# A change to a kernel

A Trainium2 kernel in Tile. Each change is traced through the code before it is run; then its result is given, and at the end why.

## The inputs

From the reference program:

~~~python
D_MODEL = 1024
BATCH = 1
SEQ = 256
DEPTH = 2
CTX_LEN = 256
GRID_W = 64
HEAD_DIM = 64
ATTN_WIDTH = D_MODEL // 2
SGU_WIDTH = D_MODEL // 4
FOURIER_WIDTH = D_MODEL // 4
MIX_WIDTH = ATTN_WIDTH + SGU_WIDTH + FOURIER_WIDTH
N_Q_HEADS = ATTN_WIDTH // HEAD_DIM
N_KV_HEADS = N_Q_HEADS // 4
KV_WIDTH = N_KV_HEADS * HEAD_DIM
SGU_HEAD_DIM = 64
N_SGU_HEADS = SGU_WIDTH // SGU_HEAD_DIM
FOURIER_GROUP_DIM = 64
N_FOURIER_GROUPS = FOURIER_WIDTH // FOURIER_GROUP_DIM
IN_WIDTH = ATTN_WIDTH + 2 * KV_WIDTH + 2 * SGU_WIDTH + FOURIER_WIDTH
Q_END = ATTN_WIDTH
K_END = Q_END + KV_WIDTH
V_END = K_END + KV_WIDTH
U_END = V_END + SGU_WIDTH
G_END = U_END + SGU_WIDTH
WINDOW = 128
BLOCK = 128
CHUNK = 128
D_FF = 4 * D_MODEL
ROPE_THETA = 10000.0
EPS = 1e-6
NEG_INF = -1e30
DEPTH_2 = 1
PLE_DIM = 256
LRU_WIDTH = D_MODEL
LRU_BLOCKS = 8
LRU_BLOCK = LRU_WIDTH // LRU_BLOCKS
CONV_WIDTH = 4
LRU_C = 8.0
LRU_A_MIN = 0.9
LRU_A_MAX = 0.999
GLA_HEADS = 4
GLA_RANK = 16
GLA_TAU = 16.0
def setup_inputs(seed=0):
    out = dict(first_inputs(seed))
    for name, value in second_inputs(seed + 1).items():
        if name != "x":
            out[name + "_2"] = value
    return out
def setup_inputs(seed=0):
    import zlib
    import numpy as np
    out = dict(_drawn_inputs(seed))
    spreads = {}
    factors = {'sink': 8.0,
     'b_sgu': 7.235,
     'g_sgu': 36.945,
     'ln2_g_2': 8.696,
     'ln2_b_2': 8.138,
     'w_ple_gate_2': 23.648,
     'b_ple_gate_2': 200.0,
     'p_2': 5.972,
     'w_ple_2': 5.931}
    for name, (base, spread) in spreads.items():
        noise = np.random.default_rng([zlib.crc32(name.encode()), seed]).standard_normal(out[name].shape)
        drawn = base * np.exp(spread * noise) if base else spread * noise
        out[name] = __import__('jax').numpy.asarray(drawn.astype(out[name].dtype))
    for name, factor in factors.items():
        out[name] = (out[name] * factor).astype(out[name].dtype)
    return out
~~~

## The kernel

This version passes the check below. Parts that the changes do not touch are left out, as marked.

~~~python
import math
from contextlib import ExitStack
import numpy as np
import concourse.bass as bass
import concourse.tile as tile
from concourse import mybir
from concourse._compat import with_exitstack
F32 = mybir.dt.float32
F32R = mybir.dt.float32r
U8 = mybir.dt.uint8
U32 = mybir.dt.uint32
I32 = mybir.dt.int32
AF = mybir.ActivationFunctionType
ALU = mybir.AluOpType
AX = mybir.AxisListType
PSUM = bass.MemoryType.PSUM
P = 128
D = 1024
S = 256
T = 512
KC = 8
NE = 32
CAP = 64
EPS = 1e-6
EPS5 = 1e-5
ALPHA = 2.0 ** 0.25
XS = (256, 512, 1)
CS = (0, 256, 0)
# ... lines 29 to 96 left out
def layout(i):
    A = {}
# ... lines 99 to 145 left out
    A["b_up"] = np.ascontiguousarray(i["b_up_2"][0].reshape(NE, 4, 512).transpose(1, 0, 2).reshape(P, 512))
# ... lines 147 to 149 left out
    A["w_ple"] = np.ascontiguousarray(i["w_ple_2"][0].reshape(2, P, D).transpose(1, 0, 2))
# ... lines 151 to 153 left out
def bcast(ap, parts):
    return bass.AP(tensor=ap.tensor, offset=ap.offset, ap=[[0, parts]] + list(ap.ap))
class Emit:
    def __init__(self, tc, A, out, cap=CAP):
        self.tc, self.nc, self.A, self.out, self.cap = tc, tc.nc, A, out, cap
        self.flip = 0
    def run(self):
        with ExitStack() as top:
# ... lines 162 to 164 left out
            self.cst = top.enter_context(tc.tile_pool(name="cst", bufs=1, side="left"))
            with ExitStack() as sx:
                self.xp = sx.enter_context(tc.tile_pool(name="xp", bufs=1, side="left"))
                self.load_consts()
                with ExitStack() as s1:
                    self.work_pools(s1, "1", "left")
                    self.c1 = s1.enter_context(tc.tile_pool(name="c1", bufs=1, side="left"))
                    self.hp = s1.enter_context(tc.tile_pool(name="hp", bufs=2, side="left"))
                    self.block1()
                self.keep = top.enter_context(tc.tile_pool(name="keep", bufs=1, side="right"))
                self.h1 = self.keep.tile([P, 2, D], F32, name="h1")
                s2 = ExitStack()
                self.work_pools(s2, "2", "right")
                self.late = s2.enter_context(tc.tile_pool(name="late", bufs=1, side="right"))
                with ExitStack() as s3:
                    self.b2 = s3.enter_context(tc.tile_pool(name="b2", bufs=1, side="left"))
# ... lines 181 to 183 left out
            s2.close()
            self.ring(top, "w3", 2, "left")
            with ExitStack() as s4:
                self.moe(s4, (self.w_up(0), self.w_dn(0)))
    def ring(self, st, name, n, side):
        pool = st.enter_context(self.tc.tile_pool(name=name, bufs=n, side=side))
        self.rings += [pool] * n
        self.turn = len(self.rings) - n
    def work_pools(self, st, tag, side):
# ... lines 193 to 202 stand in the diff
        self.xT = self.xp.tile([P, KC, T], F32, tag="x", name="xT")
        self.cc = self.const("cc", [P, KC, 2])
        self.ident = self.const("ident", [P, P])
        self.prm = self.const("prm", [P, NPRM])
        self.ones = cst.tile([P, P], F32, name="ones")
        nc.vector.memset(self.ones, 1.0)
        self.nhalf = cst.tile([P, 1], F32, name="nhalf")
        nc.vector.memset(self.nhalf, -0.5)
# ... lines 211 to 228 stand in the diff
        o, w = PRM[name]
        n = n or w
        return self.prm[:, o + l * n:o + l * n + n]
    def mm(self, out, lhsT, rhs, start=True, stop=True):
        self.nc.tensor.matmul(out, lhsT, rhs, start=start, stop=stop)
    def tr(self, out, in_):
        k = in_.shape[0]
        self.nc.tensor.transpose(out, in_, self.ident[:k, :k])
    def add(self, out, a, b):
        self.flip ^= 1
        (self.nc.vector if self.flip else self.nc.gpsimd).tensor_add(out, a, b)
    def bank(self, tag="mm", bufs=None, shape=(P, 512)):
        return self.ps.tile(list(shape), F32, tag=tag, name=tag, bufs=bufs)
    def aux(self):
        return self.bank("aux", 3)
    def slot(self):
        pool = self.rings[self.turn % len(self.rings)]
        self.turn += 1
        return pool.tile([P, 2048], F32, tag="raw", name="raw")
    def load(self, src):
        raw = self.slot()
        dst = raw
        if len(src.shape) == 3:
            dst = raw.rearrange("p (a b) -> p a b", a=src.shape[1])
        self.nc.sync.dma_start(dst, src)
        return raw
    def weight(self, src, cut):
        raw = self.load(src).rearrange("p (k n) -> p k n", n=src.shape[2])
        k, n = src.shape[1:]
        out = []
        for j in range(2):
            r = raw[:, j * k // 2:(j + 1) * k // 2, :] if cut == 0 else raw[:, :, j * n // 2:(j + 1) * n // 2]
            shape = [P] + list(r.shape[1:])
            hi = self.wh.tile(shape, F32R, tag="whi", name="whi")
            lo = self.wh.tile(shape, F32R, tag="wlo", name="wlo")
            self.nc.scalar.activation(hi, r, AF.Copy)
# ... lines 265 to 267 left out
    def split(self, f, hi, lo):
        self.nc.scalar.activation(hi, f, AF.Copy)
        self.nc.gpsimd.tensor_sub(lo, f, hi.bitcast(F32))
    def gemm_t(self, out, w, m, h, c0, c1, ks=range(KC), first=True, last=True):
        (wh, wl), (hh, hl) = w, h
        ks = list(ks)
        for i, k in enumerate(ks):
# ... lines 275 to 277 left out
            self.mm(out, b, hh[:, k, c0:c1], False, last and i == len(ks) - 1)
    def gemm_r(self, out, w, h, t0):
        hh, hl = h
        nk = w[0][0].shape[1]
# ... lines 282 to 289 left out
    def htiles(self, n=T):
# ... lines 291 to 295 left out
    def rstd(self, parts, n, scale, eps):
        return self.spread(self.rcol(parts, n, scale, eps), n)
    def rcol(self, parts, n, scale, eps):
        nc = self.nc
        nt = n // P
        pa = self.aux()
# ... lines 302 to 304 left out
        r = self.tm.tile([P, 4], F32, tag="r", name="r", bufs=6)
        nc.vector.tensor_scalar(r[:, :nt], pa[:, :nt], scale, eps, op0=ALU.mult, op1=ALU.add)
        nc.gpsimd.tensor_tensor(r[:, :nt], r[:, :nt], self.nhalf.to_broadcast([P, nt]), op=ALU.pow)
        return r
    def spread(self, r, n):
        pb = self.aux()
        for t in range(n // P):
            self.tr(pb[:, t * P:t * P + P], r[:, t:t + 1].to_broadcast([P, P]))
        return pb
    def square(self, acc, src, n=2):
        nc = self.nc
        k = len(acc)
        if k < n:
            s = self.tm.tile([P, S], F32, tag="acc", name="sacc", bufs=3)
            nc.scalar.activation(s, src, AF.Square)
            acc.append(s)
            return
        q = self.tm.tile([P, S], F32, tag="sq", name="sq")
        nc.scalar.activation(q, src, AF.Square)
# ... lines 324 to 337 stand in the diff
            f = self.tm.tile([P, S], F32, tag="nf", name="nf")
            nc.vector.tensor_mul(t, self.xT[:, k, c0:c1], R[:, 0:S])
            nc.vector.tensor_scalar(f, t, g[:, k, r:r + 1], sh[:, k, r:r + 1], op0=ALU.mult, op1=ALU.add)
            self.split(f, hh[:, k, c0:c1], hl[:, k, c0:c1])
    def post(self, l, n, st, y, rc):
        nc = self.nc
        c0, c1, r = st
        gg = self.der[l][:, n]
        R = self.spread(rc, S)
        for k in range(KC):
            t = self.tm.tile([P, S], F32, tag="nt", name="nt")
            nc.vector.scalar_tensor_tensor(t, y[:, k, :], gg[:, k, r:r + 1], R[:, 0:S], op0=ALU.mult, op1=ALU.mult)
            self.add(self.xT[:, k, c0:c1], self.xT[:, k, c0:c1], t)
    def ada_setup(self):
        nc, cst = self.nc, self.c1
        sg = cst.tile([P, KC, 2], F32, name="sg")
        nc.scalar.activation(sg, self.cc, AF.Sigmoid)
        self.sil = cst.tile([P, KC, 32], F32, name="sil")
        nc.vector.memset(self.sil, 0.0)
# ... lines 357 to 383 stand in the diff
        gb = self.pr(name, 8, l)[:, :, None].to_broadcast([P, KC, 2])
        nc.vector.scalar_tensor_tensor(self.der[l][:, n], self.mod[l][:, 8 * sec:8 * sec + 8, :],
                                       1.0 if n < 2 else 0.0, gb, op0=ALU.add, op1=ALU.mult)
    def layer(self, l, h, streams):
        tc, nc, A = self.tc, self.nc, self.A
        with tc.tile_pool(name="mx%d" % l, bufs=1, side="left") as mx:
            m = {}
            for st in streams:
                m[st[2]] = self.ytile("mT")
# ... lines 393 to 395 left out
            for st in streams:
                merge(st)
                self.merge(l, m[st[2]], st, h)
                y, acc = self.ytile("yT"), []
                for c in range(4):
                    w = self.weight(A["w_out"][l, c], 1)
                    for j in range(2):
                        p = self.bank()[:, :S]
                        self.gemm_t(p, w[j], 0, h, st[0], st[1])
                        nc.scalar.activation(y[:, 2 * c + j, :], p, AF.Copy)
                        self.square(acc, y[:, 2 * c + j, :], 1)
                ys[st[2]] = y, self.rcol(acc[:1], S, 1.0 / D, EPS)
        self.ff(l, streams, ys)
    def mixers(self, l, mx, h, m, streams):
        nc, A = self.nc, self.A
        both = len(streams) == 2
        c0 = 0 if both else 256
        qT = mx.tile([P, 4, T], F32, name="qT")
        kT = mx.tile([P, T], F32, name="kT")
        vt = mx.tile([P, 4, P], F32, name="vt")
        uT = mx.tile([P, 2, T], F32, name="uT")
        gt = mx.tile([P, 4, 256], F32, name="gt")
        ft = mx.tile([P, 4, 256], F32, name="ft")
        ws = mx.tile([P, 4, P], F32, name="ws")
# ... lines 420 to 431 stand in the diff
            t1 = self.tm.tile([P, S], F32, tag="nt", name="rt")
            t2 = self.tm.tile([P, S], F32, tag="nf", name="rt2")
            nc.gpsimd.tensor_mul(t1, dst, self.rope[:, 0, :])
            nc.vector.tensor_mul(t2, pr[:, :256], self.rope[:, 1, :])
            nc.gpsimd.tensor_add(dst, t1, t2)
        def kv():
            w = self.weight(A["w_in"][l, 0], 1)
            p = self.bank()
            self.gemm_t(p, w[0], 0, h, 0, T)
            nc.scalar.activation(kT, p, AF.Copy)
            rope(kT[:, 256:512])
            p = self.bank()
            self.gemm_t(p, w[1], 0, h, 0, T)
            vT = self.tm.tile([P, T], F32, tag="ev", name="vT", bufs=1)
            nc.scalar.activation(vT, p, AF.Copy)
            pt = self.aux()
            for t in range(4):
                self.tr(pt[:, t * P:t * P + P], vT[:, t * P:t * P + P])
            nc.vector.tensor_copy(vt.rearrange("p a b -> p (a b)"), pt)
# ... lines 451 to 456 stand in the diff
                    nc.scalar.activation(qT[:, 2 * c + j, c0:T], p, AF.Copy)
# ... lines 458 to 492 stand in the diff
        return rest
    def attend(self, mx, t, qT, kT, vt, sk, am, m):
        nc = self.nc
        nk = 256 if t < 2 else 512
        nb = nk // P
        mT = m[t // 2]
        pT = po = None
        for g in range(4):
            ps = self.bank("sc", 1, (P, 2, 512))
            for kv in range(2):
                self.mm(ps[:, kv, :nk], qT[64 * kv:64 * kv + 64, g, t * P:t * P + P], kT[64 * kv:64 * kv + 64, 0:nk])
# ... lines 504 to 506 left out
            for kv in range(2):
                si = sk[:, 2 * g + kv:2 * g + kv + 1]
                if t < 2:
                    nc.vector.tensor_scalar(s[:, kv, :nk], ps[:, kv, :nk], 0.125, si, op0=ALU.mult, op1=ALU.max,
                                            accum_out=mm[:, kv:kv + 1])
                else:
                    nc.vector.tensor_tensor_reduce(out=s[:, kv, :nk], in0=ps[:, kv, :nk], in1=am[:, (384, 0)[t - 2]:(896, 512)[t - 2]],
# ... lines 514 to 516 left out
            nc.vector.tensor_sub(e, sk[:, 2 * g:2 * g + 2], mm)
# ... lines 518 to 527 left out
            for kv in range(2):
                pp = self.aux()
                for b in range(nb):
                    self.tr(pp[:, b * P:b * P + P], s[:, kv, b * P:b * P + P])
                dst = pT[:, 4 * kv:4 * kv + nb, g % 2, :]
                src = pp[:, :nk].rearrange("p (b q) -> p b q", b=nb)
                if kv == 0:
                    nc.scalar.activation(dst, src, AF.Copy)
                else:
                    nc.vector.tensor_copy(dst, src)
# ... lines 538 to 546 left out
    def sgu(self, mx, st, gt, uT, ws, bs, gs, mT):
# ... lines 548 to 556 left out
        nc.gpsimd.tensor_tensor(z, z, self.nhalf.to_broadcast([P, 8]), op=ALU.pow)
        g2 = g.rearrange("p t (h d) -> p (t h) d", d=64)
        nc.vector.tensor_mul(g2, g2, z[:, :, None].to_broadcast([P, 8, 64]))
        for hp in range(2):
            p = self.bank()[:, :S]
            for t in range(2):
                for q in range(2):
                    hd = 2 * hp + q
                    self.mm(p[64 * q:64 * q + 64, t * P:t * P + P], g[:, t, hd * 64:hd * 64 + 64], ws[:, hd, :])
            tmp = self.tm.tile([P, S], F32, tag="nt", name="st")
            nc.vector.scalar_tensor_tensor(tmp.rearrange("p (t q) -> p t q", t=2),
                                           p.rearrange("p (t q) -> p t q", t=2), gs[:, hp:hp + 1],
                                           bs[:, hp, None, :].to_broadcast([P, 2, P]), op0=ALU.mult, op1=ALU.add)
            nc.vector.tensor_mul(mT[:, 4 + hp, :], tmp, uT[:, hp, st[0]:st[1]])
    def fourier(self, st, ft, mT):
        nc = self.nc
        for c in range(2):
            p = self.bank()
            for t in range(2):
                self.mm(p, ft[:, st[0] // P + t, c * P:c * P + P], self.dft_s[:, t, :], t == 0, t == 1)
            a = self.tm.tile([P, T], F32, tag="ev", name="fa", bufs=1)
            nc.scalar.activation(a, p, AF.Copy)
            p2 = self.bank()[:, :S]
            self.mm(p2, self.dft_c[:, 0, :], a[:, 0:256], True, False)
            self.mm(p2, self.dft_c[:, 1, :], a[:, 256:512], False, True)
            nc.vector.tensor_copy(mT[:, 6 + c, :], p2)
    def merge(self, l, mT, st, h):
        nc = self.nc
        gm = self.pr("g_mix", 8, l)
        c0, c1, _ = st
        for (a, b) in ((4, 6), (6, 8), (0, 4)):
            acc = []
            for k in range(a, b):
                self.square(acc, mT[:, k, :])
            R = self.rstd(acc[:2], S, 1.0 / ((b - a) * P), EPS)
            for k in range(a, b):
                f = self.tm.tile([P, S], F32, tag="nf", name="nf")
                nc.vector.scalar_tensor_tensor(f, mT[:, k, :], gm[:, k:k + 1], R[:, 0:S], op0=ALU.mult, op1=ALU.mult)
                self.split(f, h[0][:, k, c0:c1], h[1][:, k, c0:c1])
    def ff(self, l, streams, ys):
        tc, nc, A = self.tc, self.nc, self.A
        NG = 8
        both = len(streams) == 2
        lo, hi = (0, T) if both else (256, T)
        with tc.tile_pool(name="ffp%d" % l, bufs=2, side="left") as fp:
            h = self.htiles()
            at = {}
            def atile(g):
                if g not in at:
                    at[g] = (fp.tile([P, 4, T], F32R, tag="ah", name="ah"),
                             fp.tile([P, 4, T], F32R, tag="al", name="al"))
                return at[g]
            def up(g, c0, c1):
                ah, al = atile(g)
# ... lines 611 to 616 stand in the diff
                        k = 2 * c + j
                        r = fp.tile([P, T], F32, tag="rl", name="rl")[:, :n]
                        f = fp.tile([P, T], F32, tag="rf", name="rf")[:, :n]
                        nc.scalar.activation(r, p, AF.Relu)
                        nc.vector.tensor_mul(f, r, r)
                        nc.scalar.activation(ah[:, k, c0:c1], r, AF.Square)
                        nc.gpsimd.tensor_sub(al[:, k, c0:c1], f, ah[:, k, c0:c1].bitcast(F32))
            yt = {}
            def down(g):
                a = at.pop(g)
                last = g == NG - 1
# ... lines 628 to 633 stand in the diff
                            self.gemm_t(p, w[i // 2], i % 2, a, c0, c1, ks=range(4))
                            for st in sts:
                                y, acc = yt[st[2]]
                                o = y[:, 4 * c + i, :]
                                q = p[:, st[0] - c0:st[1] - c0]
                                if g == 0:
                                    nc.scalar.activation(o, q, AF.Copy)
                                else:
                                    nc.vector.tensor_add(o, o, q)
                                if last:
                                    self.square(acc, o, 1)
            for st in streams:
                y, rc = ys[st[2]]
                self.post(l, 2, st, y, rc)
                self.pre(l, 1, st, h)
                if both:
                    up(0, st[0], st[1])
                    up(1, st[0], st[1])
            if not both:
# ... lines 653 to 668 stand in the diff
                self.post(l, 3, st, y, self.rcol(acc[:1], S, 1.0 / D, EPS))
                if both:
                    self.pre(1, 0, st, self.h)
    def block2(self):
        tc, nc, A, bp = self.tc, self.nc, self.A, self.b2
        sm = self.const("smask", [P, 2, S], pool=bp)
        wg = self.const("w_glr", [P, KC, 16], pool=bp)
        gw = bp.tile([16, 512], F32, tag="E", name="gw")
        nc.scalar.dma_start(gw, A["gla_w"])
        x = self.xT[:, :, 256:512]
        def b4(name, bufs=1):
            return bp.tile([P, 4, S], F32, tag=name, name=name, bufs=bufs)
# ... lines 681 to 684 left out
        def proj(evac, cnt):
            for c in range(cnt):
                w = self.weight(A["w_in2"][n[0]], 1)
                n[0] += 1
                for m in range(2):
                    p = self.bank()[:, :S]
# ... lines 691 to 693 left out
        proj(lambda m, p: nc.scalar.activation(q[:, m, :], p, AF.Copy, scale=128.0 ** -0.5), 2)
        pg = self.aux()
        for k in range(KC):
            self.mm(pg[:16, :S], wg[:, k, :], x[:, k, :], k == 0, k == KC - 1)
        gl = self.tm.tile([16, S], F32, tag="nt", name="gl")
        nc.scalar.activation(gl, pg[:16, :S], AF.Copy)
        for t in range(2):
            for c in range(2):
                p = self.aux()
                for b in range(4):
                    self.tr(p[:, b * P:b * P + P], x[:, 4 * c + b, t * P:t * P + P])
                nc.scalar.activation(self.h1[:, t, 512 * c:512 * c + 512], p, AF.Copy)
        u2 = self.xp.tile([P, 2, KC, S], F32, tag="x", name="u2")
        xc, ya = u2[:, 0], u2[:, 1]
        proj(lambda m, p: nc.scalar.activation(k_[:, m, :], p, AF.Copy), 2)
        b64, b128 = b4("b64"), b4("b128")
        zb, t1 = b4("Q", 2), b4("Q", 2)
        gb = self.pr("gla_b")
        pz = self.bank("sc", 1, (P, 4, S))
        for hd in range(4):
            self.mm(pz[:, hd, :], gw[:, hd * P:hd * P + P], gl)
# ... lines 715 to 719 left out
        for hd in range(4):
# ... lines 721 to 767 left out
    def block2_end(self):
        nc, A, lp = self.nc, self.A, self.late
        yh, yl = self.y2
        xt = self.h1
# ... lines 772 to 775 left out
        for nh in range(2):
            pt = [self.bank(), self.bank()]
# ... lines 778 to 815 left out
    def gla(self, b4, q, k, b64, b128, v):
        nc, bp = self.nc, self.b2
# ... lines 818 to 832 left out
        for n, L in enumerate((128,) + LEVELS):
# ... lines 834 to 849 left out
            Q, K = b4("Q", 2), b4("K", 2)
# ... lines 851 to 863 left out
        acc = b4("K", 2)
        for hd in range(4):
# ... lines 866 to 876 left out
        for hp in range(2):
            R = self.rstd([acc[:, 2 * hp:2 * hp + 2, :].rearrange("p a b -> p (a b)")], 512, 1.0 / 256, EPS5)
            for j in range(2):
                hd = 2 * hp + j
# ... lines 881 to 885 left out
    def lru(self, b4, lw, xc, ya):
        nc, tm = self.nc, self.tm
        lam = self.pr("lam")
        z = tm.tile([P, 64], F32, tag="ev", name="lam", bufs=1)
# ... lines 890 to 926 left out
    def router(self, bp, hT):
        nc, A = self.nc, self.A
        wr = self.const("w_router", [P, KC, NE], pool=bp)
        ls = self.const("lstrict", [P, P], pool=bp)
        io = bp.tile([P, NE], F32, name="io32")
        nc.scalar.dma_start(io, A["iota"][:, 0:NE])
        br = bp.tile([P, NE], F32, name="brow")
        nc.scalar.dma_start(br, bcast(A["b_router"][0], P))
        lg = bp.tile([P, 2, NE], F32, name="lg")
        m8 = bp.tile([P, 2, 8], F32, name="m8")
        ix = bp.tile([P, 2, 8], U32, name="ix")
        xf = bp.tile([P, 2, 8], F32, name="xf")
        g4 = bp.tile([P, 2, 8], F32, name="g4")
        oh = bp.tile([P, 4, NE], F32, name="oh")
        M = bp.tile([P, 2, NE], F32, name="M")
        G = self.G
        pl = self.aux()
        for t in range(2):
            for k in range(KC):
                self.mm(pl[:, t * NE:t * NE + NE], hT[:, k, t * P:t * P + P], wr[:, k, :], k == 0, k == KC - 1)
            nc.vector.tensor_add(lg[:, t, :], pl[:, t * NE:t * NE + NE], br)
# ... lines 948 to 954 left out
            nc.vector.tensor_tensor(oh, io[:, None, :].to_broadcast([P, 4, NE]),
                                    xf[:, t, 0:4, None].to_broadcast([P, 4, NE]), op=ALU.is_equal)
            nc.vector.tensor_reduce(M[:, t, :], oh.rearrange("p k e -> p e k"), axis=AX.X, op=ALU.add)
            nc.vector.tensor_mul(oh, oh, g4[:, t, 0:4, None].to_broadcast([P, 4, NE]))
            nc.vector.tensor_reduce(G[:, t, :], oh.rearrange("p k e -> p e k"), axis=AX.X, op=ALU.add)
        pr = self.aux()
        self.mm(pr[:, 0:NE], ls, M[:, 0, :])
        self.mm(pr[:, NE:2 * NE], ls, M[:, 1, :], True, False)
        self.mm(pr[:, NE:2 * NE], self.ones, M[:, 0, :], False, True)
# ... lines 964 to 970 stand in the diff
        nc.vector.tensor_scalar(rk, rk, -1.0, None, op0=ALU.add)
        pt = self.aux()
        for t in range(2):
            self.tr(pt[:NE, t * P:t * P + P], G[:, t, :])
        nc.vector.tensor_copy(self.GT, pt[:NE, 0:S])
    def w_up(self, e):
        return [self.load(self.A["w_up"][e, k * P:k * P + P, :]) for k in range(KC)]
    def w_dn(self, e):
        return [self.load(self.A["w_down"][e, 2 * c * P:2 * c * P + 2 * P, :].rearrange("(i p) d -> p i d", p=P))
                for c in range(4)]
    def moe(self, st, W0):
        tc, nc, A, C = self.tc, self.nc, self.A, self.cap
        mp = st.enter_context(tc.tile_pool(name="moe", bufs=2, side="right"))
        mc = st.enter_context(tc.tile_pool(name="moec", bufs=1, side="right"))
        pa = st.enter_context(tc.tile_pool(name="pacc", bufs=1, space=PSUM))
        ps = st.enter_context(tc.tile_pool(name="pmoe", bufs=2, space=PSUM))
        self.ps = ps
        self.tm = mp
        slot, load, w_up, w_dn = self.slot, self.load, self.w_up, self.w_dn
        def aux():
            return ps.tile([P, 512], F32, tag="aux", name="aux", bufs=2)
        io = self.const("iota", [P, S], pool=mc)
        bu = self.const("b_up", [P, 512], pool=mc)
        pw = mc.tile([P, 2, D], F32, name="pw")
        W = {0: W0}
        ms = slot()
        nc.sync.dma_start(ms[:NE, 0:D], A["b_down"])
        nc.sync.dma_start(ms[:, D:D + 512], A["p_t"].rearrange("p a b -> p (a b)"))
        acc = [[pa.tile([P, 512], F32, name="acc%d%d" % (t, hh)) for hh in range(2)] for t in range(2)]
        for t in range(2):
            for hh in range(2):
                self.mm(acc[t][hh], self.GT[:, t * P:t * P + P], ms[:NE, 512 * hh:512 * hh + 512], True, False)
        def gather(es, b, n):
            w = n * C
            oh = mp.tile([P, 2, w], F32, tag="oh%d" % n, name="oh", bufs=1)
            for t in range(2):
                nc.vector.tensor_tensor(oh[:, t, :].rearrange("p (e s) -> p e s", e=n),
                                        io[:, None, C * b:C * b + C].to_broadcast([P, n, C]),
                                        self.rk[:, t, es:es + n, None].to_broadcast([P, n, C]), op=ALU.is_equal)
            xg = mp.tile([P, KC, w], F32, tag="xg%d" % n, name="xg", bufs=2 if n > 1 else 1)
            for k in range(0, KC, 2):
                p = aux()
# ... lines 1013 to 1018 left out
        def block(e, b, xg, o, W):
# ... lines 1020 to 1053 left out
            p = aux()
            for c in range(4):
                self.tr(p[:, c * P:c * P + P], uc[:, c * P:c * P + P])
            aT = mp.tile([P, 4, 2, 64], F32, tag="aT", name="aT", bufs=1)
            nc.scalar.activation(aT.rearrange("p c h s -> p (c h s)"), p, AF.Copy)
            pd = aux()
            for k in range(KC):
                for h in range(2):
                    self.mm(pd[64 * h:64 * h + 64, :], aT[:, k % 4, k // 4, :],
                            dn[k // 2][:, (k % 2) * D + 512 * h:(k % 2) * D + 512 * h + 512], k == 0, k == KC - 1)
            y = mp.tile([P, 512], F32, tag="y", name="y", bufs=1)
            nc.vector.tensor_copy(y, pd)
            for t in range(2):
                for h in range(2):
                    self.mm(acc[t][h], gT[64 * h:64 * h + 64, t * P:t * P + P], y[64 * h:64 * h + 64, :], False, False)
        nb = -(-S // C)
        xg = nx = gather(0, 0, 4)
        for e in range(NE):
            if e % 4 == 0:
                xg = nx
            if e % 4 == 2 and e + 2 < NE:
                nx = gather(e + 2, 0, 4)
            block(e, 0, xg, (e % 4) * C, W.pop(e))
            if e == 0:
                wl = load(A["w_ple"].rearrange("p a b -> p (a b)"))
                for t in range(2):
                    for h in range(2):
                        p = aux()
                        for k in range(2):
                            self.mm(p, ms[:, D + k * S + t * P:D + k * S + t * P + P],
                                    wl[:, k * D + 512 * h:k * D + 512 * h + 512], k == 0, k == 1)
                        nc.scalar.activation(pw[:, t, 512 * h:512 * h + 512], p, AF.Copy)
            if e + 1 < NE:
                W[e + 1] = w_up(e + 1), w_dn(e + 1)
        w1, w3 = self.rings[0], self.rings[-1]
        wg = [[w1.tile([P, 2048], F32, tag="raw", name="wg") for nh in range(2)] for kh in range(2)]
        r0 = w3.tile([P, 2048], F32, tag="raw", name="r0")
        r1 = mc.tile([P, D], F32, name="r1")
        for kh in range(2):
            for nh in range(2):
                nc.sync.dma_start(wg[kh][nh], A["w_gate"][kh, nh].rearrange("p a b -> p (a b)"))
        nc.sync.dma_start(r0[:, 0:D], bcast(A["rows"][2], P))
# ... lines 1096 to 1108 stand in the diff
        for t in range(2):
            for h in range(2):
                self.mm(acc[t][h], self.ident[:NE, :P], zero, False, True)
        for t in range(2):
            n = self.h1[:, t, :]
            for h in range(2):
                s = slice(512 * h, 512 * h + 512)
                nc.vector.scalar_tensor_tensor(n[:, s], n[:, s], ALPHA, acc[t][h], op0=ALU.mult, op1=ALU.add)
            self.norm_tok(n, n)
            hT = mp.tile([P, KC, P], F32, tag="xg4", name="h2T")
            for c in range(2):
                p = aux()
                for b in range(4):
                    self.tr(p[:, b * P:b * P + P], n[:, (4 * c + b) * P:(4 * c + b) * P + P])
                for b in range(4):
                    k = 4 * c + b
                    nc.scalar.activation(hT[:, k, :], p[:, b * P:b * P + P], AF.Identity,
                                         scale=self.pr("ln2_g")[:, k:k + 1], bias=self.pr("ln2_b")[:, k:k + 1])
            nc.vector.tensor_mul(n, n, rows[0])
            nc.vector.tensor_add(n, n, rows[1])
            for h in range(2):
                p = aux()
# ... lines 1131 to 1139 left out
def kernel(**inputs):
# ... lines 1141 to 1144 left out
    A = {n: nc.dram_tensor(n, a.shape, mybir.dt.from_np(a.dtype), kind="ExternalInput").ap() for n, a in arrays.items()}
    out = nc.dram_tensor("out", (S, D), F32, kind="ExternalOutput").ap()
# ... lines 1147 to 1149 left out
    return r.results[0]["out"].reshape(1, S, D)
~~~

## The check

Each version is built for the chip and then run in the instruction-level simulator with its race detector on. The run must end, and the outputs must be finite and agree with the reference within bounds. A version can fail by a data race, a semaphore race, a deadlock, NaN or inf, wrong values, a read of memory that it has not written, or a refusal by the build. The simulator fills memory that was never written with NaN and refuses most reads of bytes that still belong to an earlier tile. Tile gives a tile its slot at its first write; tiles of one tag take their slots in the order in which the code first writes them, while other ready work may be reordered; a deadlock over slots is found when the kernel is built. The race detector takes semaphore waits and drains, with what follows from them, as order. Queue order serves between TensorE's matmuls and transposes, except in the row-tile case below; on another engine it does not order a compute instruction's write after an earlier compute instruction's read, whatever the distance. It also counts as data races, when nothing orders them, two engines on one PSUM bank and 32-partition quadrant, reads included; two matmuls from different row tiles of one tiling mode into one bank and quadrant; and two Pool instructions in which different Q7 cores both read or both write the same 16 partitions, the cores being counted from each operand's start partition. A wait on an engine's compute instruction covers its earlier compute instructions. Most reads of SBUF or PSUM bytes last written under another tensor's name are refused, padding included.

## Change 1, to the kernel above

~~~diff
--- before.py
+++ after.py
@@ -193,10 +193,10 @@
         tc = self.tc
         self.wh = st.enter_context(tc.tile_pool(name="wh" + tag, bufs=3, side=side))
         self.tm = st.enter_context(tc.tile_pool(name="tm" + tag, bufs=2, side=side))
-        self.ps = st.enter_context(tc.tile_pool(name="ps" + tag, bufs=3, space=PSUM))
-    def const(self, name, shape, dt=F32, pool=None):
+        self.ps = st.enter_context(tc.tile_pool(name="ps" + tag, bufs=2, space=PSUM))
+    def const(self, name, shape, dt=F32, pool=None, q=None):
         t = (pool or self.cst).tile(shape, dt, name="c_" + name)
-        self.nc.scalar.dma_start(t, self.A[name])
+        (q or self.nc.scalar).dma_start(t, self.A[name])
         return t
     def load_consts(self):
         nc, A, cst = self.nc, self.A, self.cst
@@ -211,18 +211,20 @@
         self.rk = cst.tile([P, 2, NE], F32, name="rk")
         self.G = cst.tile([P, 2, NE], F32, name="G")
         self.GT = cst.tile([NE, S], F32, name="GT")
-        self.cnt = cst.tile([1, NE], I32, name="cnt")
+        self.cnt = cst.tile([1, NE + 9], I32, name="cnt")
     def block1(self):
+        for c0, c1, _ in (XS, CS):
+            self.nc.sync.dma_start(self.xT[:, :, c0:c1], self.A["xt"][:, :, c0:c1])
+        R = [self.norm(st) for st in (XS, CS)]
         self.ada_setup()
-        self.ada(0, 0, True)
-        self.rotT = self.const("rotT", [P, P], pool=self.c1)
-        self.rope = self.const("rope", [P, 2, S], pool=self.c1)
-        self.dft_s = self.const("dft_s", [P, 2, 512], pool=self.c1)
-        self.dft_c = self.const("dft_c", [P, 2, P], pool=self.c1)
-        self.ada_fin(0, 0)
+        self.todo = self.ada(0, 0)
+        self.tick(KC)
+        self.todo = self.ada(0, 1, 2)
+        self.rotT = self.const("rotT", [P, P], pool=self.c1, q=self.nc.sync)
+        self.rope = self.const("rope", [P, 2, S], pool=self.c1, q=self.nc.sync)
         h = self.htiles()
-        self.pre(0, 0, XS, h)
-        self.pre(0, 0, CS, h)
+        self.pre(0, 0, XS, h, R[0])
+        self.pre(0, 0, CS, h, R[1])
         self.layer(0, h, (XS, CS))
         self.layer(1, self.h, (XS,))
     def pr(self, name, n=None, l=0):
@@ -324,14 +326,17 @@
         s = acc[k % n]
         (nc.vector, nc.gpsimd)[k % n].tensor_add(s, s, q)
         acc.append(s)
-    def pre(self, l, n, st, h):
+    def norm(self, st):
+        acc = []
+        for k in range(KC):
+            self.square(acc, self.xT[:, k, st[0]:st[1]])
+        return self.rstd(acc[:2], S, 1.0 / D, EPS)
+    def pre(self, l, n, st, h, R=None):
         nc = self.nc
         c0, c1, r = st
         g, sh = self.der[l][:, n], self.mod[l][:, 24 * n:24 * n + 8]
-        acc = []
-        for k in range(KC):
-            self.square(acc, self.xT[:, k, c0:c1])
-        R = self.rstd(acc[:2], S, 1.0 / D, EPS)
+        if R is None:
+            R = self.norm(st)
         hh, hl = h
         for k in range(KC):
             t = self.tm.tile([P, S], F32, tag="nt", name="nt")
@@ -357,27 +362,33 @@
         nc.vector.tensor_mul(self.sil[:, :, 0:2], self.cc, sg)
         self.mod = [cst.tile([P, 48, 2], F32, name="mod%d" % l) for l in range(2)]
         self.der = [cst.tile([P, 4, KC, 2], F32, name="der%d" % l) for l in range(2)]
-    def ada(self, l, g, load_x=False):
+    def ada(self, l, *gs):
         nc = self.nc
-        ps = self.aux()
-        for k in range(KC):
-            raw = self.load(self.A["w_ada"][l, k * P:k * P + P, g * 2048:g * 2048 + 2048])
-            if load_x and k in (2, 5):
-                c0 = (256, 0)[k == 5]
-                nc.sync.dma_start(self.xT[:, :, c0:c0 + 256], self.A["xt"][:, :, c0:c0 + 256])
-            for j in range(4):
-                self.mm(ps[32 * j:32 * j + 32, :], self.sil[:, k, :], raw[:, j * 512:j * 512 + 512],
-                        k == 0, k == KC - 1)
-        ev = self.tm.tile([P, T], F32, tag="ev", name="adev", bufs=1)
-        nc.scalar.activation(ev, ps, AF.Copy)
-        pt = self.aux()
-        for b in range(4):
-            self.tr(pt[:, b * P:b * P + P], ev[:, b * P:b * P + P])
-        src = pt.rearrange("p (b j r) -> p j b r", b=4, j=4)[:, :, :, 0:2]
-        ba = self.pr("b_ada", 48, l)[:, 16 * g:16 * g + 16]
-        nc.vector.tensor_add(
-            self.mod[l][:, 16 * g:16 * g + 16, :].rearrange("p (j b) r -> p j b r", j=4), src,
-            ba.rearrange("p (j b) -> p j b", j=4)[:, :, :, None].to_broadcast([P, 4, 4, 2]))
+        for g in gs:
+            ps = self.bank("ada", 1)
+            for k in range(KC):
+                raw = self.load(self.A["w_ada"][l, k * P:k * P + P, g * 2048:g * 2048 + 2048])
+                for j in range(4):
+                    self.mm(ps[32 * j:32 * j + 32, :], self.sil[:, k, :], raw[:, j * 512:j * 512 + 512],
+                            k == 0, k == KC - 1)
+                if k < KC - 1:
+                    yield
+            ev = self.tm.tile([P, T], F32, tag="ev", name="adev", bufs=1)
+            nc.scalar.activation(ev, ps, AF.Copy)
+            pt = self.aux()
+            for b in range(4):
+                self.tr(pt[:, b * P:b * P + P], ev[:, b * P:b * P + P])
+            src = pt.rearrange("p (b j r) -> p j b r", b=4, j=4)[:, :, :, 0:2]
+            ba = self.pr("b_ada", 48, l)[:, 16 * g:16 * g + 16]
+            nc.vector.tensor_add(
+                self.mod[l][:, 16 * g:16 * g + 16, :].rearrange("p (j b) r -> p j b r", j=4), src,
+                ba.rearrange("p (j b) -> p j b", j=4)[:, :, :, None].to_broadcast([P, 4, 4, 2]))
+            for n in ((0,), (2,), (1, 3))[g]:
+                self.ada_fin(l, n)
+            yield
+    def tick(self, n=1):
+        for _ in range(n):
+            next(self.todo, None)
     def ada_fin(self, l, n):
         nc = self.nc
         name, sec = (("g_pre_mix", 1), ("g_pre_ff", 4), ("g_post_mix", 2), ("g_post_ff", 5))[n]
@@ -420,12 +431,16 @@
         bs = mx.tile([P, 2, P], F32, name="bs")
         sk = mx.tile([P, 8], F32, name="sk")
         am = mx.tile([P, 896], F32, name="am")
-        nc.scalar.dma_start(sk, bcast(A["sink"][l], P))
-        nc.scalar.dma_start(am, A["amask"])
-        nc.scalar.dma_start(ws, A["w_sgu"][l])
-        for hd in range(4):
-            q = hd % 2
-            nc.scalar.dma_start(bs[64 * q:64 * q + 64, hd // 2, :], bcast(A["b_sgu"][l, hd], 64))
+        def small():
+            nc.sync.dma_start(sk, bcast(A["sink"][l], P))
+            nc.sync.dma_start(am, A["amask"])
+            nc.sync.dma_start(ws, A["w_sgu"][l])
+            for hd in range(4):
+                q = hd % 2
+                nc.sync.dma_start(bs[64 * q:64 * q + 64, hd // 2, :], bcast(A["b_sgu"][l, hd], 64))
+        def tick(n):
+            if both:
+                self.tick(n)
         def rope(dst):
             pr = self.aux()
             self.mm(pr[:, :256], self.rotT, dst)
@@ -451,6 +466,7 @@
         def q():
             for c in range(2):
                 w = self.weight(A["w_in"][l, 1 + c], 1)
+                tick(2)
                 for j in range(2):
                     p = self.bank()[:, :T - c0]
                     self.gemm_t(p, w[j], 0, h, c0, T)
@@ -458,35 +474,39 @@
                     rope(qT[:, 2 * c + j, 256:512])
         if both:
             kv()
+            small()
+            self.dft_s = self.const("dft_s", [P, 2, 512], pool=self.c1, q=nc.sync)
+            self.dft_c = self.const("dft_c", [P, 2, P], pool=self.c1, q=nc.sync)
             q()
         else:
+            small()
             q()
             kv()
         for t in (2, 3):
             self.attend(mx, t, qT, kT, vt, sk, am, m)
+            tick(2)
         if both:
             for t in (0, 1):
                 self.attend(mx, t, qT, kT, vt, sk, am, m)
+                tick(2)
+        tick(1)
         w = self.weight(A["w_in"][l, 3], 1)
         for j in range(2):
             p = self.bank()[:, :T - c0]
             self.gemm_t(p, w[j], 0, h, c0, T)
             nc.scalar.activation(uT[:, j, c0:T], p, AF.Gelu_apprx_tanh)
+        tick(1)
         w = self.weight(A["w_in"][l, 4], 0)
         for t in range(c0 // P, 4):
             p = self.bank()[:, :256]
             self.gemm_r(p, w, h, t * P)
             nc.scalar.activation(gt[:, t, :], p, AF.Gelu_apprx_tanh)
+        tick(2)
         w = self.weight(A["w_in"][l, 5], 0)
         for t in range(c0 // P, 4):
             p = self.bank()[:, :256]
             self.gemm_r(p, w, h, t * P)
             nc.vector.tensor_copy(ft[:, t, :], p)
-        if both:
-            self.ada(0, 1)
-            self.ada(0, 2)
-            for n in range(1, 4):
-                self.ada_fin(0, n)
         def rest(st):
             self.sgu(mx, st, gt, uT, ws, bs, self.pr("g_sgu", 2, l), m[st[2]])
             self.fourier(st, ft, m[st[2]])
@@ -611,6 +631,8 @@
                 n = c1 - c0
                 for c in range(2):
                     w = self.weight(A["w_ff1"][l, 2 * g + c], 1)
+                    if both and g > 1:
+                        self.tick()
                     for j in range(2):
                         p = self.bank()[:, :n]
                         self.gemm_t(p, w[j], 0, h, c0, c1)
@@ -628,6 +650,8 @@
                 cuts = [(st[0], st[1], (st,)) for st in streams] if last else [(lo, hi, streams)]
                 for c in range(2):
                     w = self.weight(A["w_ff2"][l, g, c], 1)
+                    if both:
+                        self.tick()
                     for c0, c1, sts in cuts:
                         for i in range(4):
                             p = self.bank()[:, :c1 - c0]
@@ -653,16 +677,13 @@
                 up(0, lo, hi)
             for st in streams:
                 yt[st[2]] = (self.ytile("yF"), [])
+            if both:
+                self.todo = self.ada(1, 0, 1, 2)
             for g in range(NG):
                 if g + 1 < NG and (g > 0 or not both):
                     up(g + 1, lo, hi)
                 down(g)
-                if both and g in (2, 4):
-                    self.ada(1, (g - 2))
             if both:
-                self.ada(1, 1)
-                for n in range(4):
-                    self.ada_fin(1, n)
                 self.h = self.htiles()
             for st in streams:
                 y, acc = yt[st[2]]
@@ -964,7 +985,11 @@
         pc = self.aux()
         self.mm(pc[:, 0:NE], self.ones, M[:, 0, :], True, False)
         self.mm(pc[:, 0:NE], self.ones, M[:, 1, :], False, True)
-        nc.vector.tensor_copy(self.cnt, pc[0:1, 0:NE])
+        cf = bp.tile([1, NE + 9], F32, name="cf")
+        nc.vector.tensor_copy(cf[:, 0:NE], pc[0:1, 0:NE])
+        nc.vector.tensor_reduce(cf[:, NE:NE + 1], cf[:, 0:NE], axis=AX.X, op=ALU.max)
+        nc.vector.tensor_reduce(cf[:, NE + 1:], cf[:, 0:NE].rearrange("p (a b) -> p a b", b=4), axis=AX.X, op=ALU.max)
+        nc.vector.tensor_copy(self.cnt, cf)
         rk = self.rk
         nc.vector.scalar_tensor_tensor(rk.rearrange("p t e -> p (t e)"), pr[:, 0:2 * NE], 1.0,
                                        M.rearrange("p t e -> p (t e)"), op0=ALU.add, op1=ALU.mult)
@@ -1096,13 +1121,16 @@
         nc.sync.dma_start(r0[:, D:2 * D], bcast(A["rows"][3], P))
         nc.sync.dma_start(r1, bcast(A["rows"][4], P))
         self.rings = self.rings[4:-1]
-        for e in range(NE):
-            cn = nc.values_load(self.cnt[0:1, e:e + 1], min_val=0, max_val=S)
-            for b0, b1 in ((1, 2), (2, nb)):
-                with tc.If(cn > C * b0):
+        def count(i):
+            return nc.values_load(self.cnt[0:1, i:i + 1], min_val=0, max_val=S)
+        def more(es, b0, b1):
+            for e in es:
+                with tc.If(count(e) > C * b0):
                     wo = w_up(e), w_dn(e)
                     for b in range(b0, b1):
                         block(e, b, gather(e, b, 1), 0, wo)
+        more(range(NE), 1, 2)
+        more(range(NE), 2, nb)
         rows = (r0[:, 0:D], r0[:, D:2 * D], r1)
         zero = mp.tile([NE, 512], F32, tag="y", name="zero", bufs=1)
         nc.vector.memset(zero, 0.0)
~~~

### Trace

1. Hunks in order.
- `work_pools`: default PSUM bufs 3 to 2; `const` takes a queue `q`.
- `load_consts`: `cnt` grows to [1, 41] int32.
- `block1`: x loaded first on sync; two norms kept in `R`; `ada` is a generator driven by `tick`; constants move to sync.
- `norm` is split out of `pre`.
- `ada`: bank tag "ada", bufs 1, yields per k, `ada_fin` inside.
- `mixers`: `small()` on sync, `dft_*` created there, ticks; the trailing ada calls go.
- `ff`: ticks in `up` and `down`, a new generator; the old calls go.
- `router`: tile `cf` [1, 41], two max reduces, copy to `cnt`.
- `moe`: all 1..2 overflow blocks, then all 2..nb blocks, with `values_load` per If.

2. PSUM space in phase 1. Before: mm 3, aux 3, sc (2x512 fp32 = 4 KiB) 2, which is 8. The old version passed with all 8 banks taken, so no further tag exists there. After: mm 2, aux 3, sc 2, ada 1 = 8 banks. Phase 2 opens its pool after `s1` closes: mm 2, aux 3, sc [P, 4, 256] 2 = 7 from the printed tags. The Trainium skill gives 8 banks, so both fit.

3. Do two mm banks suffice? `mixers`, `down`, `up`, `sgu` hold one `p`. `fourier` holds `p`, copies it to `a`, then takes `p2`. `block2_end` takes `pt = [self.bank(), self.bank()]`, exactly two; the next `nh` waits for the release. Whether a third is wanted while both live is in lines 778 to 815, left out, as are parts of `attend`, `gla` and `lru`. The printed lines show no holder of three, so this remains an unseen risk only.

4. Is there a cycle over aux slots? `R = [self.norm(st) for st in (XS, CS)]` writes pa0, R0, pa1, R1 in that order. pa0 is free after `rcol`'s `tensor_scalar`, so R1 takes its slot. R0 and R1 then stay live until `pre`, which needs `der[0]`, which needs `pt = self.aux()`. The third slot, pa1's, is free after its `tensor_scalar`, before R1 is even written. Slots come from a free pool at first write, so `pt` gets it without waiting for R0. `ps` in `ada` no longer uses aux: `self.bank("ada", 1)`. Had it used aux, it would still be dead by the time `pt` is read. Between the norms and the two `pre` calls no other aux is written: `self.todo = self.ada(0, 1, 2)` only creates the generator. No cycle.

5. Do the norms read what is written? xT columns 256:512 then 0:256 are loaded by `nc.sync.dma_start` ahead of `norm` in program order; `ones`, `nhalf`, `ident` come from `load_consts`. Tag acc has bufs 3 and four sacc tiles: the fourth waits for the first pair's use in `rcol`, which depends on nothing later. tag r has 6 bufs for two. `pre` multiplies the same x by `R[:, 0:S]`, and xT is not altered in between. Values match.

6. Ticks for `ada(0, 0)`. Calls 1 to 7 stop after k = 0..6. Call 8 does k = 7, skips the inner yield, evacuates, adds to mod[0][0:16], runs `ada_fin(0, 0)` (sec 1, columns 8..15) and yields. `tick(KC)` is 8, so `pre(0, 0)` finds der n = 0 and shift 0..7.

7. Ticks for `ada(0, 1, 2)`: 16 needed. `q()`: c = 0, 1 at 2 each, 4. attend t = 2, 3: 8. t = 0, 1: 12. Then 1, 1, 2: 16. Call 8 finishes g = 1 (columns 16..31) and `ada_fin(0, 2)`, sec 2, 16..23. Call 16 finishes g = 2 (32..47), then n = 1 (sec 4, 32..39) and n = 3 (sec 5, 40..47). `post(0, 2)` and `pre(0, 1)` with shift 24..31 come later in `ff`. All are written before being read.

8. Ticks for `ada(1, 0, 1, 2)`: 24 needed. At g = 0 with both, no `up`; `down(0)` gives 2. For g = 1..6, `up(g+1)` gives 2 and `down` 2, making 26. `down(7)` makes 28. Calls 25 to 28 return None through `next(self.todo, None)`. `pre(1, 0, st, self.h)` follows the loop, so der[1] and mod[1] are whole. `up(0)` and `up(1)` precede the new generator and are excluded by `g > 1`. Layer 1 has `both` false and never ticks. Raw loads number 24 per layer as before, so the ring turn stays consistent.

9. Can an open ada group be damaged by interleaving? Its bank is its own, and `k == 0` starts each 32-partition quadrant. The Trainium skill (PSUM) confines the clear to one bank and its written quadrants, so gemms in mm banks leave its bits alone. Column tiles differ with K = 128, so no two row tiles meet. Between groups, g = 1 ends with the `ev` copy, and g = 2's first write to the sole "ada" slot waits for that copy. That copy depends on the finished matmuls and on the sole `ev` slot. `ev` (bufs 1) is written and consumed with no yield inside; `vT` ended in `kv` and `fa` comes later.

10. Could raw slots tie up? In `q()`, `weight` loads raw, converts it, and then two ada raws are read by matmuls traced immediately. No raw remains held across a yield. Every wait points to earlier instructions.

11. Moved constants. `rotT` and `rope` precede `layer`, and `kv` reads them first. `dft_s` and `dft_c` are made in layer 0 after `kv()` and read only by `fourier` in `rest`. Their pool c1 is still open; tiles of c1 were already created after hp opened. Layer 1 skips creation but reads the same attributes before `s1` closes. `small()` precedes every `attend`, and writes sk, am, ws and both halves of bs; in layer 1 it runs before `q()`. sync is a HWDGE queue, and these are plain same-dtype copies, which it permits.

12. Router. `cf[:, 0:NE]` is copied from PSUM by vector. The first reduce reads 32 values into column 32. The second reads [1, 8, 4] and writes columns 33..40, eight values: 32 + 1 + 8 = 41. All columns are written before `tensor_copy(self.cnt, cf)`. The reduce runs along the free axis, which VectorE permits, and its writes do not overlap its reads. Same-engine reads after writes carry Tile's semaphores. Counts up to 256 convert exactly. Growth is 36 plus 164 bytes before padding; the SBUF total cannot be formed.

13. Overflow blocks. With C = 64, nb = 4. First pass: each e with count above 64 adds block 1. Second pass: each e above 128 adds blocks 2 and 3. Before, the same pairs ran expert by expert; only the sum order in `acc` moves. `count(i)` reads `cnt[0:1, i:i+1]` with i 0..31, written in router. Loads stay 12 raws in each of 64 Ifs, all consumed inside. Each register value serves one comparison, a shorter life than before. The closing `zero` matmul still follows both calls.

14. Weighing. No printed line gives a fault. The riskiest new access is the pair of R banks held over `pt`; it closes on `ps = self.bank("ada", 1)` and pa1's early release. What remains is an unseen phase 2 passage wanting a third mm bank, and the small SBUF growth. The forecast is a pass.

Verdict before the run: it passes the check (chance of passing: 85 in 100).

### Result

The version passed the check.

## Why change 1 passed

A near version deadlocked:

~~~text
DeadlockException: Deadlock detected!
Tile raw_15572 (needed by I-15544, BassTileConditionalBlock from kernel.py::1112) is waiting for a slot of tag 'raw' (without tag= or offset=, a tile's tag is its name) of pool 'w3' (bufs=2); only 1 of that tag's slots is held (by r0_15521), but this control-flow block can't start until as many are free as its body uses.
If the tiles on a line above must be live at the same time, raise bufs= for their tag or give some of them another tag.
  line 1157, in kernel: with tile.TileContext(nc) as tc:
~~~

From that version to this one (the hunks that bear on the fault; 13 others are left out):

~~~diff
--- before.py
+++ after.py
@@ -1109,9 +1130,6 @@
                     for b in range(b0, b1):
                         block(e, b, gather(e, b, 1), 0, wo)
-        for i in range(NE // 4):
-            with tc.If(count(NE + 1 + i) > C):
-                more(range(4 * i, 4 * i + 4), 1, 2)
-        with tc.If(count(NE) > 2 * C):
-            more(range(NE), 2, nb)
+        more(range(NE), 1, 2)
+        more(range(NE), 2, nb)
         rows = (r0[:, 0:D], r0[:, D:2 * D], r1)
         zero = mp.tile([NE, 512], F32, tag="y", name="zero", bufs=1)
~~~

The riskiest place is the overflow pass in `moe`, where control flow meets the ring slots. `r0 = w3.tile(...)` holds one of w3's two "raw" slots until the tail reads `rows`. The message gives the rule: a control-flow block cannot start until as many slots are free as its body uses.

The near version wrapped four experts in `with tc.If(count(NE + 1 + i) > C):`, the block at kernel.py::1112, so one body held `more(range(4 * i, 4 * i + 4), 1, 2)`, 4 × 12 = 48 raw loads. It needed more of w3 than the one slot left, and r0's release lies after the block.

This version calls `more(range(NE), 1, 2)` and `more(range(NE), 2, nb)` flat. Each `with tc.If(count(e) > C * b0):` holds only `wo = w_up(e), w_dn(e)`, 8 + 4 = 12 loads. `self.rings = self.rings[4:-1]` leaves w3 one entry in the ring, so a short body likely draws w3 at most once, while 48 loads come round to it again. The ring's length is left out, so that count is inferred. The passing kernel was protected by the same 12-load bodies.

The ticks complete 8, 16 and 24 steps before their results are read.

The trace in hindsight. The forecast was right. Steps 4 and 6 to 8 close the `ada` part: 8, 16 and 28 calls against 8, 16 and 24 needed, and aux slots that free in time. Step 13 reached the deciding place and counted 12 raws in each of 64 Ifs, but closed it on "all consumed inside"; it did not ask how many w3 slots a body needs at entry while r0 holds one. Step 14 therefore named the R banks as the main risk, which the near run does not bear out. Steps 3 and 12 left open a third mm bank in phase 2 and the SBUF total; the pass settles both for the build. Nothing here was run on a chip.

To carry over. When Ifs are regrouped or nested in Tile, count for each outermost block how many slots of each tag its whole body draws, and compare with the slots free at entry while tiles read after the block, such as r0, still hold some.
